# A change to a kernel

A Trainium2 kernel in Tile for eight cores. Each change is traced through the code before it is run; then its result is given, and at the end why.

## The inputs

From the reference program:

~~~python
D_MODEL = 2048
BATCH = 1
SEQ = 256
DEPTH = 1
CTX_LEN = 256
GRID_W = 64
Q_BLOCK = 128
ROPE_THETA = 10000.0
EPS = 1e-6
ADA_CHUNKS = 6
A_HEADS = 16
A_KV_HEADS = 4
A_HEAD_DIM = 128
B_HEADS = 8
B_HEAD_DIM = 64
B_V_DIM = 2 * B_HEAD_DIM
A_Q = A_HEADS * A_HEAD_DIM
A_KV = A_KV_HEADS * A_HEAD_DIM
B_QK = B_HEADS * 2 * B_HEAD_DIM
B_V = B_HEADS * B_V_DIM
KV_WIDTH = 2 * A_KV + B_QK + B_V
IN_WIDTH = KV_WIDTH + A_Q + B_QK + 2 * D_MODEL
D_FF = -(-8 * D_MODEL // (3 * 256)) * 256
kernel_name = "hybrid_gqa_diffattn_prefix_dit_block"
_drawn_inputs = setup_float32
def setup_float32(seed: int = 0) -> dict:
    key = jax.random.key(0)
    ks = jax.random.split(key, 24)
    f32 = jnp.float32
    L = DEPTH
    def w(k, shape, fan_in, s=1.0):
        return jax.random.normal(k, shape, f32) * (s * fan_in ** -0.5)
    def gain(k, shape):
        return 1.0 + 0.05 * jax.random.normal(k, shape, f32)
    return {
        'x': jax.random.normal(ks[0], (BATCH, SEQ, D_MODEL), f32),
        'c': jax.random.normal(ks[1], (BATCH, D_MODEL), f32),
        'ctx': jax.random.normal(ks[2], (BATCH, CTX_LEN, D_MODEL), f32),
        'c_ctx': jax.random.normal(ks[3], (D_MODEL,), f32),
        'w_ada': w(ks[4], (L, D_MODEL, ADA_CHUNKS * D_MODEL), D_MODEL, 0.5),
        'b_ada': 0.02 * jax.random.normal(ks[5], (L, ADA_CHUNKS * D_MODEL), f32),
        'norm1_g': gain(ks[6], (L, D_MODEL)),
        'w_in': w(ks[7], (L, D_MODEL, IN_WIDTH), D_MODEL),
        'q_norm_a': gain(ks[8], (L, A_HEAD_DIM)),
        'k_norm_a': gain(ks[9], (L, A_HEAD_DIM)),
        'q_norm_b': gain(ks[10], (L, B_HEAD_DIM)),
        'k_norm_b': gain(ks[11], (L, B_HEAD_DIM)),
        'lam_q1': 0.1 * jax.random.normal(ks[12], (L, B_HEAD_DIM), f32),
        'lam_k1': 0.1 * jax.random.normal(ks[13], (L, B_HEAD_DIM), f32),
        'lam_q2': 0.1 * jax.random.normal(ks[14], (L, B_HEAD_DIM), f32),
        'lam_k2': 0.1 * jax.random.normal(ks[15], (L, B_HEAD_DIM), f32),
        'subln_g': gain(ks[16], (L, B_V_DIM)),
        'w_br_a': w(ks[17], (L, A_Q, D_MODEL), A_Q),
        'w_br_b': w(ks[18], (L, B_V, D_MODEL), B_V),
        'w_out': w(ks[19], (L, D_MODEL, D_MODEL), D_MODEL),
        'norm2_g': gain(ks[20], (L, D_MODEL)),
        'w_ff_gate': w(ks[21], (L, D_MODEL, D_FF), D_MODEL),
        'w_ff_up': w(ks[22], (L, D_MODEL, D_FF), D_MODEL),
        'w_ff_down': w(ks[23], (L, D_FF, D_MODEL), D_FF),
    }
def setup_float32(seed=0):
    import zlib
    import numpy as np
    out = dict(_drawn_inputs(seed))
    spreads = {}
    factors = {'norm1_g': 8.0,
     'q_norm_a': 8.0,
     'k_norm_a': 8.0,
     'q_norm_b': 8.0,
     'k_norm_b': 8.0,
     'lam_q1': 8.0,
     'lam_k1': 4.166,
     'lam_q2': 64.0,
     'lam_k2': 8.0,
     'subln_g': 7.505,
     'norm2_g': 3.681}
    for name, (base, spread) in spreads.items():
        noise = np.random.default_rng([zlib.crc32(name.encode()), seed]).standard_normal(out[name].shape)
        drawn = base * np.exp(spread * noise) if base else spread * noise
        out[name] = __import__('jax').numpy.asarray(drawn.astype(out[name].dtype))
    for name, factor in factors.items():
        out[name] = (out[name] * factor).astype(out[name].dtype)
    return out
def setup_inputs():
    return {k: jnp.asarray(v).astype(jnp.bfloat16) for k, v in setup_float32(0).items()}
~~~

## The kernel

This version passes the check below. Parts that the changes do not touch are left out, as marked.

~~~python
import math
import numpy as np
import ml_dtypes
import concourse.bass as bass
from concourse import mybir
BF = mybir.dt.bfloat16
F32 = mybir.dt.float32
F16 = mybir.dt.float16
AF = mybir.ActivationFunctionType
ALU = mybir.AluOpType
AX = mybir.AxisListType
C8 = ("core_a", "core_b", "hbm")
EPS = 1e-6
# ... lines 14 to 35 left out
def kernel(tc, ins, outs):
    nc = tc.nc
    V, A, P, T, S = nc.vector, nc.scalar, nc.gpsimd, nc.tensor, nc.sync
    SYNC = mybir.DependencyInfo(mybir.DependencyClass.Sync, mybir.DependencyReason.DATA)
    NOSYNC = mybir.DependencyInfo(mybir.DependencyClass.NoSync, mybir.DependencyReason.DATA)
    hist = []
    def wd(dst, src):
        d = S.dma_start(out=dst, in_=src)
        if len(hist) >= 8:
            tc.add_manual_dep(d.ins, hist[-LIMIT].ins.name, SYNC, reason="bound the loads in flight")
# ... lines 46 to 51 left out
    with tc.sbuf_pool(name="cst", bufs=1) as cst, \
# ... lines 53 to 56 left out
        def bank(name="pb"):
            return psp.tile([128, 512], F32, tag="b", name=name)
        def bankp(name="pp"):
            return ppp.tile([128, 512], F32, tag="p", name=name)
        def bankb(name="pbb"):
# ... lines 62 to 69 left out
        gss = cst.tile([128, 8, 2], F32, name="gss")
        bufA = cst.tile([128, 4112], BF, name="bufA")
        bufO = cst.tile([128, 8, 256], BF, name="bufO")
        bufB = cst.tile([128, 2, 8, 256], BF, name="bufB")
        hbuf = cst.tile([128, 8192], BF, name="hbuf")
        hT = hbuf[:, 0:4096].bitcast(F16).rearrange("p (k n) -> p k n", k=16)
        hcT = hbuf[:, 4096:8192].bitcast(F16).rearrange("p (k n) -> p k n", k=16)
        cg = bufA[:, 0:4096].bitcast(F16).rearrange("p (r k n) -> p r k n", r=8, k=16)
        xg = bufB[:].rearrange("p j r n -> p (j r n)").bitcast(F16).rearrange("p (r k n) -> p r k n", r=8, k=16)
        with tc.collective(replica_groups=GROUPS, shared_outs=[g1[:], gss[:], bufA[:], bufB[:], bufO[:]], sems=16) as cc:
            sem = list(cc.sems)
            def send(dst, src, pat="R p f -> S p R f", form="repeat"):
                s = sem.pop(0)
                inc = cc.remote_dma_broadcast_einops(dst, src, remote_sem=s, **{form: pat})
                return lambda **k: cc.wait_inc(s, inc, acquire=[dst], **k)
            def bcast(*a, block=False, **k):
                send(*a, **k)(block_collective=block)
# ... lines 87 to 90 left out
            tg = tgb[:].rearrange("p (a j n) -> p a j n", a=2, j=2)
            sq2 = cst.tile([128, 2, 256], F32, name="sq2")
# ... lines 93 to 97 left out
            ident = cst.tile([128, 128], BF, name="ident")
            identh = cst.tile([128, 128], F16, name="identh")
            grp = cst.tile([128, 128], F32, name="grp")
            mhalf = cst.tile([128, 16], F32, name="mhalf")
            ones = cst.tile([128, 128], F32, name="ones")
# ... lines 103 to 114 left out
            def warm(n, bk=bankp):
                pw_ = bk("warm")
                for _ in range(n):
                    T.matmul(pw_[:], identh[:], xst[:].rearrange("p i k n -> p (i k n)")[:, 0:512], start=True, stop=True)
# ... lines 119 to 162 left out
            EN = mybir.EngineType
            with tc.manual_schedule(engines={EN.PE, EN.DVE, EN.Activation, EN.Pool, EN.SP}):
# ... lines 165 to 211 left out
                warm(10)
# ... lines 213 to 216 left out
                for d in dB[:4]:
                    tc.add_manual_dep(d.ins, m1_done[-1].ins.name, SYNC, reason="the first exchanges go ahead of the loads")
                wait_x()
                wait_1()
                wait_c = send(cg.rearrange("p r k n -> p r (k n)"), xst[:, 1, :, :].rearrange("p k n -> p (k n)"))
                tc.add_manual_dep(cc.last_trigger.ins, dB[3].ins.name, SYNC, reason="the first loads go ahead of the exchange of ctx")
                V.scalar_tensor_tensor(out=A1[:], in0=g1[:, :, 1, :, :], scalar=1.0,
                                       in1=n1g.rearrange("p (r j) -> p r j", r=8).unsqueeze(3).to_broadcast([128, 8, 2, 2]),
                                       op0=ALU.add, op1=ALU.mult)
                def modulate(hdst, src, cond):
                    for k in range(16):
                        r, j = k // 2, k % 2
                        sca, shi = A1[:, r, j, cond:cond + 1], g1[:, r, 0, j, cond:cond + 1]
                        dst, s_ = hdst[:, k, :].rearrange("p (r n) -> p r n", r=8), src[:, :, k, :]
                        if k % 3 != 2:
                            V.tensor_scalar(out=dst, in0=s_, scalar1=sca, scalar2=shi, op0=ALU.mult, op1=ALU.add)
# ... lines 233 to 240 stand in the diff
                for k in range(0, 16, 4):
                    wd(wgt[ab][:, k:k + 4, :], win[:, k:k + 4, bass.ds(pid * 256 + GT[ab], 256)])
            wd(xo[:], ins["x"][0].rearrange("(t p) c -> p t c", p=128)[:, :, bass.ds(pid * 256, 256)])
            def wload(src, nk, step):
                w = slot()[:, 0:256 * nk].rearrange("p (k c) -> p k c", k=nk)
                for k in range(0, nk, step):
                    wd(w[:, k:k + step, :], src[0].rearrange("(k p) c -> p k c", p=128)[:, k:k + step, :])
                return w
            wbb = wload(ins["w_br_b"], 8, 4)
            wba = wload(ins["w_br_a"], 16, 4)
            for ch in (2, 3, 4):
                wa[ch] = load_ada(ch)
            wot = wload(ins["w_out"], 16, 4)
            qk = cst.tile([128, 2, 5, 128], F16, name="qk")
            kc = cst.tile([128, 2, 2, 128], F16, name="kc")
            vv = cst.tile([128, 4, 2, 128], BF, name="vv")
            kT = cst.tile([128, 2, 512], F16, name="kT")
            qT = cst.tile([128, 4, 256], F16, name="qT")
            P.memset(qT[:, 2:4, :], 0.0)
            oT = cst.tile([128, 3, 256], BF, name="oT")
            def f_tile(n, name):
                return tmp.tile([128, 384], F32, tag="f", bufs=7, name=name)[:, 0:n]
            def sums(parts, n, width, mid=None):
                sj = tmp.tile([128, 384], F32, tag="sj", bufs=2, name="sj")[:, 0:n * width]
                A.activation(sj, parts, AF.Square, scale=width ** -0.5)
                ms = tmp.tile([128, 4], F32, tag="ms", bufs=4, name="ms")
                V.reduce_sum(ms[:, 0:n], sj.rearrange("p (n w) -> p n w", n=n), axis=AX.X)
                V.tensor_scalar(out=ms[:, 0:n], in0=ms[:, 0:n], scalar1=EPS, scalar2=None, op0=ALU.add)
                rr = tmp.tile([128, 4], F32, tag="rr", bufs=6, name="rr")
                if mid is not None:
                    mid()
                P.tensor_tensor(out=rr[:, 0:n], in0=ms[:, 0:n], in1=mhalf[:, 0:n], op=ALU.pow)
                return rr
# ... lines 274 to 286 stand in the diff
                for kv in range(2):
                    pb = bankp("pca")
                    pCA.append(pb)
                    for rt in range(2):
                        for k in range(16):
                            T.matmul(pb[:, 128 * rt:128 * rt + 128], hcT[:, k, 128 * rt:128 * rt + 128],
                                     wA[k][:, 256 + 128 * kv:384 + 128 * kv], start=(k == 0), stop=(k == 15))
                            yield 0.066
                def gate(ab, j, after=None):
                    pg = bankp("pg")
                    for k in range(16):
                        T.matmul(pg[:, 0:256], wgt[ab][:, k, 128 * j:128 * j + 128], hT[:, k, :], start=(k == 0), stop=(k == 15))
                        if k < 15:
                            yield 0.131
                    A.activation(tg[:, ab, j, :], pg[:, 0:256], AF.Tanh, scale=0.5)
                    yield 0.131
                for j in range(2):
                    yield from gate(1, j)
                mvs = [(ch, j, k) for ch in range(2, 5) for j in range(2) for k in range(16)]
                pm = []
                def matvec(n):
                    for _ in range(n):
# ... lines 309 to 311 left out
                        if not pm:
                            pm.append(bankp("pm"))
                        o = 4 * ch + 2 * j
                        T.matmul(pm[0][:, o:o + 2], wa[ch][:, k, 128 * j:128 * j + 128], sc[:, k, :], start=(k == 0), stop=(k == 15))
                for j in range(2):
                    for _ in gate(0, j):
                        matvec(3)
                        yield 0.21
                for ch in range(2, 5):
                    V.tensor_tensor(out=ad[:, ch - 2, :, :], in0=pm[0][:, 4 * ch:4 * ch + 4].rearrange("p (j c) -> p j c", j=2),
# ... lines 322 to 337 stand in the diff
                    for t in range(2):
                        T.transpose(pxo[:, 256 * j + 128 * t:256 * j + 128 * t + 128], xo[:, t, 128 * j:128 * j + 128], ident[:])
                V.tensor_copy(xoT[:].rearrange("p a b -> p (a b)"), pxo[:, 0:512])
                yield 0.131
            G = steps()
            done = [0]
# ... lines 344 to 347 left out
            def fill(us):
                while us > 0:
                    us -= step()
            def fill_to(n):
                while done[0] < n and step() < 9:
                    pass
            class Attn:
                def __init__(self, insts, vidx, bf, bb):
                    self.bf, self.bb = bf, bb
                    self.insts, self.vidx = insts, vidx
                    self.ps, self.nb, self.pr, self.sm, self.rc, self.st = [], [], [], [], {}, {}
                    self.pt, self.po = {}, {}
                def score(self):
                    for qt, inst, rq in self.insts:
                        ps = self.bf("sc")
                        T.matmul(ps[:], qT[:, inst, 128 * qt:128 * qt + 128], kT[:, inst // 2, :], start=True, stop=True)
                        self.ps.append(ps)
                def soft(self, i):
                    rq = self.insts[i][2]
                    nm = tmp.tile([128, 1], F32, tag="nm", bufs=8, name="nm")
                    V.tensor_reduce(out=nm[:], in_=self.ps[i][:], axis=AX.X, op=ALU.max, negate=True)
                    if rq is not None:
                        nb = tmp.tile([128, 1], F32, tag="nb", bufs=8, name="nb")
                        V.tensor_tensor(out=nb[:], in0=nm[:], in1=rq, op=ALU.mult)
                        nm = nb
                    pr = tmp.tile([128, 512], BF, tag="pr", bufs=4, name="pr")
                    sm = tmp.tile([128, 1], F32, tag="sm", bufs=8, name="sm")
                    A.activation(pr[:], self.ps[i][:], AF.Exp, bias=nm[:], scale=1.0 if rq is None else rq, accum_out=sm[:])
                    self.pr.append(pr)
                    self.sm.append(sm)
                def recip(self, i):
                    rc = tmp.tile([128, 1], F32, tag="rc", bufs=8, name="rc")
                    V.reciprocal(rc[:], self.sm[i][:])
                    self.rc[i] = rc
                def trans(self, i):
                    self.pt[i] = self.bb("pT")
                    for m in range(4):
                        T.transpose(self.pt[i][:, m * 128:m * 128 + 128], self.pr[i][:, 128 * m:128 * m + 128], ident[:])
                def copy(self, i, eng):
                    st = tmp.tile([128, 512], BF, tag="st", bufs=4, name="st")
                    (V.tensor_copy if eng is V else A.copy)(st[:], self.pt[i][:, 0:512])
                    self.st[i] = st
                def out(self, i):
                    self.po[i] = self.bf("po")
                    for m in range(4):
                        T.matmul(self.po[i][:, 0:128], self.st[i][:, m * 128:m * 128 + 128], vv[:, m, self.vidx, :], start=(m == 0), stop=(m == 3))
            def attend(B, f, after):
                B.score()
                for i in range(3):
                    B.soft(i)
                fill(f[0])
                B.trans(0)
                B.copy(0, V)
                B.soft(3)
                fill(f[1])
                B.trans(1)
                B.copy(1, V)
                fill(f[2])
                B.trans(2)
                B.copy(2, V)
                B.recip(0)
                B.recip(1)
                B.out(0)
                fill(f[3])
                B.trans(3)
                B.copy(3, A)
                B.out(1)
                after(0)
                fill(f[4])
                B.recip(2)
                B.recip(3)
                B.out(2)
                fill(f[5])
                B.out(3)
                after(1)
            with tc.manual_schedule(engines={EN.PE, EN.DVE, EN.Activation, EN.Pool}):
                pB = [bankp("pb") for _ in range(2)]
                pCB = [bankp("pcb") for _ in range(2)]
                def proj_B(k0, lat):
                    h_, pb, n = (hT, pB, 384) if lat else (hcT, pCB, 256)
                    for k in range(k0, k0 + 4):
                        for rt in range(2):
                            T.matmul(pb[rt][:, 0:n], h_[:, k, 128 * rt:128 * rt + 128], wB[k][:, 0:n], start=(k == 0), stop=(k == 15))
                proj_B(0, 1)
                pgv = [bank("pgv") for _ in range(2)]
                T.matmul(pgv[0][:], onesb[:], gv[:, 0:512], start=True, stop=True)
                T.matmul(pgv[1][:, 0:256], onesb[:], gv[:, 512:768], start=True, stop=True)
                for o, w_, s_ in ((0, 128, 128 ** -0.5), (128, 128, 1.0), (256, 64, 64 ** -0.5), (320, 64, 1.0)):
# ... lines 436 to 441 stand in the diff
                        for i, o in segs:
                            g_ = gq[:, o:o + 2 * half]
                            V.tensor_tensor(out=tb[:, rt, 0, i, :].rearrange("p (h d) -> p h d", h=2), in0=cosv.unsqueeze(1).to_broadcast([128, 2, half]),
                                            in1=g_.rearrange("p (h d) -> p h d", h=2), op=ALU.mult)
                            V.scalar_tensor_tensor(out=tb[:, rt, 1, i, 0:half], in0=sinv, scalar=-1.0, in1=g_[:, half:2 * half], op0=ALU.mult, op1=ALU.mult)
                            V.tensor_tensor(out=tb[:, rt, 1, i, half:2 * half], in0=sinv, in1=g_[:, 0:half], op=ALU.mult)
# ... lines 448 to 451 left out
                V.tensor_tensor(out=lp[:], in0=lv[:, 0:4:2, :], in1=lv[:, 1:4:2, :], op=ALU.mult)
                ls = cst.tile([128, 2], F32, name="ls")
                V.reduce_sum(ls[:], lp[:], axis=AX.X)
                A.activation(ls[:], ls[:], AF.Exp)
                nlam = cst.tile([128, 1], F32, name="nlam")
                V.tensor_tensor(out=nlam[:], in0=ls[:, 1:2], in1=ls[:, 0:1], op=ALU.subtract)
                V.tensor_scalar(out=nlam[:], in0=nlam[:], scalar1=-0.2, scalar2=None, op0=ALU.add)
                tables(TA, 64, 0, ((0, 0), (1, 128)))
                proj_B(4, 1)
                warm(4, bank)
# ... lines 462 to 464 left out
                sjs = [tmp.tile([128, 384], F32, tag="sj", bufs=2, name="sj")[:, 0:256] for _ in range(2)]
# ... lines 466 to 480 left out
                def rows_B(rt):
                    t1 = f_tile(256, "t1").rearrange("p (u s d) -> p u s d", u=2, s=2)
                    t2 = f_tile(256, "t2").rearrange("p (u s d) -> p u s d", u=2, s=2)
                    V.tensor_tensor(out=t1, in0=x4[rt], in1=TB[:, rt, 0, :, :].unsqueeze(2).to_broadcast([128, 2, 2, 64]), op=ALU.mult)
                    for h in range(2):
                        lo, hi = 32 * h, 32 * h + 32
                        so, sh = 32 - 32 * h, 64 - 32 * h
                        V.tensor_tensor(out=t2[:, :, :, lo:hi], in0=x4[rt][:, :, :, so:sh], in1=TB[:, rt, 1, :, lo:hi].unsqueeze(2).to_broadcast([128, 2, 2, 32]), op=ALU.mult)
                    xk = f_tile(128, "xk")
                    V.tensor_tensor(out=xk.rearrange("p (s d) -> p s d", s=2), in0=t1[:, 0, :, :], in1=t2[:, 0, :, :], op=ALU.add)
                    V.tensor_tensor(out=qk[:, rt, 4, :].rearrange("p (s d) -> p s d", s=2), in0=t1[:, 1, :, :], in1=t2[:, 1, :, :], op=ALU.add)
                    xks.append(xk)
                kg = f_tile(256, "kg")
# ... lines 494 to 496 left out
                for rt in range(2):
                    A.copy(vv[:, 2 + rt, 1, :], pB[rt][:, 128:256])
                    A.copy(vv[:, rt, 1, :], pCB[rt][:, 128:256])
                for rt in range(2):
                    V.tensor_tensor(out=kg[:, 128 * rt:128 * rt + 128].rearrange("p (n d) -> p n d", d=64), in0=pCB[rt][:, 0:128].rearrange("p (n d) -> p n d", d=64),
                                    in1=gq[:, 320:384].unsqueeze(1).to_broadcast([128, 2, 64]), op=ALU.mult)
                rms_B(8, 12)
                for s in range(2):
                    A.activation(qk[:, 0, 3, 64 * s:64 * s + 64], xks[0][:, 64 * s:64 * s + 64], AF.Copy, scale=rr[:, s:s + 1])
                V.tensor_tensor(out=kc[:, :, 1, :].rearrange("p r (s d) -> p r s d", s=2), in0=kg.rearrange("p (r s d) -> p r s d", r=2, s=2),
# ... lines 507 to 513 stand in the diff
                for rt in range(2):
                    T.transpose(pk[:, 256 + rt * 128:384 + rt * 128], qk[:, rt, 3, :], identh[:])
                for rt in range(2):
                    T.transpose(pk[:, rt * 128:rt * 128 + 128], kc[:, rt, 1, :], identh[:])
                V.tensor_copy(kT[:, 1, :], pk[:, 0:512])
                A.copy(qT[0:64, 2, :], pk[0:64, 512:768])
                A.copy(qT[64:128, 3, :], pk[64:128, 512:768])
                fill(0.9)
                def rows_A(rt):
                    a3 = pA[rt][:, 0:384].rearrange("p (u d) -> p u d", u=3)
                    if rt:
                        cp = f_tile(384, "cp")
                        A.copy(cp, pA[rt][:, 0:384])
                        a3 = cp.rearrange("p (u d) -> p u d", u=3)
                    t1a = f_tile(384, "t1a").rearrange("p (u d) -> p u d", u=3)
                    t2a = f_tile(384, "t2a").rearrange("p (u d) -> p u d", u=3)
                    V.tensor_tensor(out=t1a[:, 2, :], in0=a3[:, 2, :], in1=TA[:, rt, 0, 1, :], op=ALU.mult)
                    V.tensor_tensor(out=t1a[:, 0:2, :], in0=a3[:, 0:2, :], in1=TA[:, rt, 0, 0:1, :].to_broadcast([128, 2, 128]), op=ALU.mult)
                    for h in range(2):
                        lo, hi = 64 * h, 64 * h + 64
                        so, sh = 64 - 64 * h, 128 - 64 * h
                        V.tensor_tensor(out=t2a[:, 2, lo:hi], in0=a3[:, 2, so:sh], in1=TA[:, rt, 1, 1, lo:hi], op=ALU.mult)
                        V.tensor_tensor(out=t2a[:, 0:2, lo:hi], in0=a3[:, 0:2, so:sh], in1=TA[:, rt, 1, 0:1, lo:hi].to_broadcast([128, 2, 64]), op=ALU.mult)
# ... lines 537 to 551 left out
                def rows_A3(rt, x3, rr):
                    for u in range(3):
                        A.activation(qk[:, rt, u, :], x3[:, u, :], AF.Copy, scale=rr[:, u:u + 1])
                B = Attn([(qt, 2 + s, rr[:, 8 + 2 * qt + s:9 + 2 * qt + s]) for qt in range(2) for s in range(2)], 1, bankp, bankbp)
                def diff(g):
                    V_o = [B.po[2 * g][:, 0:128], B.po[2 * g + 1][:, 0:128]]
                    nl = tmp.tile([128, 1], F32, tag="nl", name="nl")
                    V.tensor_tensor(out=nl[:], in0=B.rc[2 * g + 1][:], in1=nlam[:], op=ALU.mult)
                    o0 = tmp.tile([128, 128], F32, tag="o0", name="o0")
                    A.activation(o0[:], V_o[0], AF.Copy, scale=B.rc[2 * g][:])
                    o1 = tmp.tile([128, 128], F32, tag="o1", name="o1")
                    V.scalar_tensor_tensor(out=o1[:], in0=V_o[1], scalar=nl[:], in1=o0[:], op0=ALU.mult, op1=ALU.add)
                    so = tmp.tile([128, 1], F32, tag="so", name="so")
                    oj = tmp.tile([128, 128], F32, tag="oj", name="oj")
                    A.activation(oj[:], o1[:], AF.Square, scale=128 ** -0.5, accum_out=so[:])
                    return o1, so
                def diff_r(o1, so):
                    V.tensor_scalar(out=so[:], in0=so[:], scalar1=EPS, scalar2=None, op0=ALU.add)
                    ro = tmp.tile([128, 1], F32, tag="ro", name="ro")
                    P.tensor_tensor(out=ro[:], in0=so[:], in1=mhalf[:, 0:1], op=ALU.pow)
                    return o1, ro
                def diff_out(o1, ro):
                    ob = tmp.tile([128, 128], BF, tag="ob", name="ob")
                    V.scalar_tensor_tensor(out=ob[:], in0=o1[:], scalar=ro[:], in1=sg[:], op0=ALU.mult, op1=ALU.mult)
                    return ob
# ... lines 577 to 583 stand in the diff
                        ds.append(rows_A2(0, *a0))
                        ds.append(diff_r(*ds[1]))
                    else:
                        ds.append(diff(1))
                attend(B, (1.2, 0.5, 0.5, 0.5, 0.5, 0.5), after_B)
                d1 = diff_r(*ds[4])
                ob0 = diff_out(*ds[3])
                fill_to(32)
# ... lines 592 to 595 left out
                fill_to(64)
                kg = f_tile(256, "kg")
                sj = tmp.tile([128, 384], F32, tag="sj", bufs=2, name="sj")
                ms = tmp.tile([128, 4], F32, tag="ms", bufs=4, name="ms")
                for rt in range(2):
                    A.activation(sj[:, 0:128], pCA[0][:, 128 * rt:128 * rt + 128], AF.Square, scale=128 ** -0.5, accum_out=ms[:, rt:rt + 1])
                a1 = rows_A2(1, *a1)
                V.tensor_scalar(out=ms[:, 0:2], in0=ms[:, 0:2], scalar1=EPS, scalar2=None, op0=ALU.add)
                rr = tmp.tile([128, 4], F32, tag="rr", bufs=6, name="rr")
                P.tensor_tensor(out=rr[:, 0:2], in0=ms[:, 0:2], in1=mhalf[:, 0:2], op=ALU.pow)
                V.tensor_tensor(out=kg.rearrange("p (n d) -> p n d", d=128), in0=pCA[0][:, 0:256].rearrange("p (n d) -> p n d", d=128),
                                in1=gq[:, 128:256].unsqueeze(1).to_broadcast([128, 2, 128]), op=ALU.mult)
                rows_A3(1, *a1)
                fill_to(64 + 32)
                fill(1.0)
                pob = bankb("pob")
                T.transpose(pob[:, 0:128], ob0[:], ident[:])
                T.transpose(pob[:, 128:256], ob1[:], ident[:])
                A.copy(oT[:, 2, :], pob[:, 0:256])
                wait_o = send(bufO[:], oT[:, 2, :])
                pka = bankh("pka")
                for u in range(3):
                    o = (512, 768, 256)[u]
                    T.transpose(pka[:, o:o + 128], qk[:, 0, u, :], identh[:])
                fill(1.2)
                for u in range(3):
                    o = (640, 896, 384)[u]
                    T.transpose(pka[:, o:o + 128], qk[:, 1, u, :], identh[:])
                V.tensor_tensor(out=kc[:, :, 0, :], in0=kg.rearrange("p (r d) -> p r d", r=2),
                                in1=rr[:, 0:2].unsqueeze(2).to_broadcast([128, 2, 128]), op=ALU.mult)
                A.copy(qT[:, 0:2, :].rearrange("p a b -> p (a b)"), pka[:, 512:1024])
                fill(0.9)
                for rt in range(2):
                    T.transpose(pka[:, rt * 128:rt * 128 + 128], kc[:, rt, 0, :], identh[:])
                V.tensor_copy(kT[:, 0, :], pka[:, 0:512])
# ... lines 631 to 695 stand in the diff
                    T.matmul(prs[:, 128 * t:128 * t + 128], ones[:], drs[:, t, :], start=True, stop=True)
                rBc.append(V.tensor_copy(rB[:], prs[:, 0:256]))
            fg = ins["w_ff_gate"][0].rearrange("(k p) c -> p k c", p=128)
            fu = ins["w_ff_up"][0].rearrange("(k p) c -> p k c", p=128)
            wg0, wg1 = {}, {}
            for k0 in range(0, 16, 4):
                w = slot()[:, 0:3072].rearrange("p (k g c) -> p k g c", k=4, g=2)
# ... lines 703 to 709 left out
            for k0 in range(0, 16, 6):
                n = min(6, 16 - k0)
                w = slot()[:, 0:640 * n].rearrange("p (k g c) -> p k g c", k=n, g=2)
                for a in range(0, n, 2):
                    for gu, f_ in enumerate((fg, fu)):
                        wd(w[:, a:a + 2, gu, :], f_[:, k0 + a:k0 + a + 2, 384:704])
                last_cols.append((k0, n, w))
# ... lines 717 to 734 stand in the diff
                    n = 128 if f < 5 else 64
                    pgt = pb[0][0:n]
                    pup = pb[1] if f < 5 else pb[0][64:128]
                    rb = rB[:] if f < 5 else rB[64:128]
                    bs = tmp.tile([128, 2], F32, tag="bs", bufs=4, name="bs")
                    for i, b_ in enumerate((pgt, pup)):
                        c_ = V.tensor_copy(bs[0:n, i:i + 1], b_[:, 256:257])
                        tc.add_manual_dep(c_.ins, rBc[0].ins.name, NOSYNC, reason="the row scales come first")
                    bg, bu = bs[0:n, 0:1], bs[0:n, 1:2]
                    ta = f_tile(256, "ta")
                    tu = f_tile(256, "tu")
                    V.tensor_tensor(out=ta[0:n], in0=pgt[:, 0:256], in1=rB[0:n], op=ALU.mult)
                    V.tensor_tensor(out=tu[0:n], in0=pup[:, 0:256], in1=rb, op=ALU.mult)
                    sl = f_tile(256, "sl")
                    A.activation(sl[0:n], ta[0:n], AF.Silu, bias=bg)
# ... lines 750 to 760 stand in the diff
                else:
                    c_ = A.copy(wl[:, k0:k0 + n, :, :], w[:, :, :, 256:320])
                tc.add_manual_dep(c_.ins, evs[-1].ins.name, NOSYNC, reason="the earlier columns come first")
            for f in (3, 4, 5):
                ff_ev(ff_mm((f,)))
            wa[5] = load_ada(5)
            ada_mv(wa[5], 5, [ad[:, 3, j, :] for j in range(2)])
            gB = cst.tile([128, 256], F32, name="gB")
            xnat = cst.tile([128, 2, 256], BF, name="xnat")
            pgB = bank("pgB")
            for j in range(2):
                dgt = tmp.tile([128, 128], F32, tag="o0", name="dgt")
                V.tensor_scalar(out=dgt[:], in0=identf[:], scalar1=ad[:, 3, j, 0:1], scalar2=None, op0=ALU.mult)
                T.matmul(pgB[:, 128 * j:128 * j + 128], ones[:], dgt[:], start=True, stop=True)
            V.tensor_copy(gB[:], pgB[:, 0:256])
# ... lines 776 to 782 stand in the diff
                w = slot()[:, 0:4096].rearrange("p (k c) -> p k c", k=2)
                for kk in range(2):
                    k = 2 * g + kk
                    for h in range(2):
                        cs_ = slice(1024 * h, 1024 * h + 1024)
                        if k < 5:
                            wd(w[:, kk, cs_], ins["w_ff_down"][0, 128 * k:128 * k + 128, cs_])
                        else:
                            wd(w[0:64, kk, cs_], ins["w_ff_down"][0, 640:704, cs_])
                            wd(w[64:128, kk, cs_], ins["w_ff_down"][0, 576:640, cs_])
                wdn.append(w)
            pT = hbuf[:, 4096:8192].rearrange("p (t s n) -> p t s n", t=2, s=8)
            fin = cst.tile([128, 2, 256], BF, name="fin")
            bo = bufA[:, 0:4096].rearrange("p (t r b) -> p t r b", t=2, r=8)
            for t in range(2):
                for c in range(4):
                    pd = (bank if c % 2 else bankp)("pd")
                    for k in range(6):
                        T.matmul(pd[:], act[:, k, 128 * t:128 * t + 128], wdn[k // 2][:, k % 2, 512 * c:512 * c + 512], start=(k == 0), stop=(k == 5))
                    o = pT[:, t, 2 * c:2 * c + 2, :].rearrange("p s n -> p (s n)")
                    V.tensor_copy(o[:, 0:256], pd[:, 0:256])
                    A.copy(o[:, 256:512], pd[:, 256:512])
                bcast(bufB[:, t, :, :], pT[:, t, :, :], pat="R p S f -> S p R f", form="rearrange")
# ... lines 806 to 813 left out
            for t in range(2):
                d = S.dma_start(out=outs[0][0, 128 * t:128 * t + 128, :].rearrange("p (r b) -> p r b", r=8), in_=bo[:, t, :, :])
                if t == 0:
                    tc.add_manual_dep(d.ins, cc.last_trigger.ins.name, NOSYNC, reason="the last exchange goes first")
~~~

## The check

Each version is built for the chip and then run in the instruction-level simulator with its race detector on. The run must end, and the outputs must be finite and agree with the reference within bounds. A version can fail by a data race, a semaphore race, a deadlock, NaN or inf, wrong values, a read of memory that it has not written, or a refusal by the build. The simulator fills memory that was never written with NaN and refuses most reads of bytes that still belong to an earlier tile. Tile gives a tile its slot at its first write; tiles of one tag take their slots in the order in which the code first writes them, while other ready work may be reordered; a deadlock over slots is found when the kernel is built.

## Change 1, to the kernel above

~~~diff
--- before.py
+++ after.py
@@ -233,8 +233,6 @@
                         else:
                             A.activation(dst, s_, AF.Identity, bias=shi, scale=sca)
                 modulate(hT, xg, 0)
-                wait_c()
-                modulate(hcT, cg, 1)
             load_wi(SEGA, wA, 512, ((0, 8), (8, 8)), 4)
             wgt = [slot()[:, 0:4096].rearrange("p (k c) -> p k c", k=16) for _ in range(2)]
             for ab in (1, 0):
@@ -274,13 +272,13 @@
             ad = cst.tile([128, 4, 2, 2], F32, name="ad")
             gm = cst.tile([128, 2], F32, name="gm")
             A2 = cst.tile([128, 2], F32, name="A2")
-            xso = cst.tile([128, 2, 257], BF, name="xso")
+            xso = [cst.tile([128, 2, 128 + t], BF, name="xso") for t in range(2)]
             xoT = cst.tile([128, 2, 256], BF, name="xoT")
             pA, pCA, pbb, mbs = [], [], [], []
             def steps():
                 for rt in range(2):
                     pA.append(bank("pa"))
-                for rt, ks in ((0, range(0, 12)), (1, range(0, 4)), (0, range(12, 16)), (1, range(4, 16))):
+                for rt, ks in ((0, range(0, 8)), (1, range(0, 8)), (0, range(8, 16)), (1, range(8, 16))):
                     for k in ks:
                         T.matmul(pA[rt][:], hT[:, k, 128 * rt:128 * rt + 128], wA[k][:, 0:512], start=(k == 0), stop=(k == 15))
                         yield 0.263
@@ -322,16 +320,18 @@
                                     in1=svT[:, 50 + ch:57 + ch:6].unsqueeze(2).to_broadcast([128, 2, 2]), op=ALU.add)
                 V.tensor_scalar(out=gm[:], in0=ad[:, 0, :, 0], scalar1=0.5, scalar2=None, op0=ALU.mult)
                 V.scalar_tensor_tensor(out=A2[:], in0=ad[:, 2, :, 0], scalar=1.0, in1=svT[:, 48:50], op0=ALU.add, op1=ALU.mult)
-                V.tensor_copy(xso[:, :, 256], ad[:, 1, :, 0])
+                V.tensor_copy(xso[1][:, :, 128], ad[:, 1, :, 0])
                 for _ in range(2):
                     pbb.append(bankp("pbb"))
-                for j in range(2):
-                    for r in range(8):
-                        T.matmul(pbb[j][:, 0:256], wbb[:, r, 128 * j:128 * j + 128], bufO[:, r, :], start=(r == 0), stop=(r == 7))
-                        yield 0.131
-                for j in range(2):
+                for t in range(2):
+                    for j in range(2):
+                        for r in range(8):
+                            T.matmul(pbb[t][:, 128 * j:128 * j + 128], wbb[:, r, 128 * j:128 * j + 128], bufO[:, r, 128 * t:128 * t + 128], start=(r == 0), stop=(r == 7))
+                            yield 0.066
+                for t in range(2):
                     mb = f_tile(256, "mb")
-                    V.scalar_tensor_tensor(out=mb[:], in0=tg[:, 1, j, :], scalar=1.0, in1=pbb[j][:, 0:256], op0=ALU.add, op1=ALU.mult)
+                    V.scalar_tensor_tensor(out=mb.rearrange("p (j n) -> p j n", j=2), in0=tg[:, 1, :, 128 * t:128 * t + 128], scalar=1.0,
+                                           in1=pbb[t][:, 0:256].rearrange("p (j n) -> p j n", j=2), op0=ALU.add, op1=ALU.mult)
                     mbs.append(mb)
                 pxo = bankb("pxo")
                 for j in range(2):
@@ -436,6 +436,8 @@
                     V.tensor_scalar(out=gq[:, o:o + w_], in0=pgv[0][:, o:o + w_], scalar1=s_, scalar2=None, op0=ALU.mult)
                 A.activation(sg[:], pgv[0][:, 384:512], AF.Copy, scale=0.8)
                 TB = cst.tile([128, 2, 2, 2, 64], F32, name="TB")
+                wait_c()
+                modulate(hcT, cg, 1)
                 def tables(tb, half, base, segs):
                     for rt in range(2):
                         cosv, sinv = rope[:, rt, base:base + half], rope[:, rt, base + half:base + 2 * half]
@@ -507,7 +509,7 @@
                                 in1=rr[:, 4:8].rearrange("p (r s) -> p r s", r=2).unsqueeze(3).to_broadcast([128, 2, 2, 64]), op=ALU.mult)
                 V.tensor_tensor(out=qk[:, 1, 3, :].rearrange("p (s d) -> p s d", s=2), in0=xks[1].rearrange("p (s d) -> p s d", s=2),
                                 in1=rr[:, 2:4].unsqueeze(2).to_broadcast([128, 2, 64]), op=ALU.mult)
-                fill(5.4)
+                fill(4.6)
                 pk = bankh("pkb")
                 for rt in range(2):
                     T.transpose(pk[:, 512 + rt * 128:640 + rt * 128], qk[:, rt, 4, :], identh[:])
@@ -577,7 +579,7 @@
                 ds = []
                 def after_B(g):
                     if g == 0:
-                        fill_to(20)
+                        fill_to(24)
                         ds.append(rows_A(0))
                         ds.append(diff(0))
                         a0 = rows_A1(0, *ds[0])
@@ -631,65 +633,108 @@
                 A.copy(vv[:, 0:2, 0, :], pCA[1][:, 0:256].rearrange("p (r d) -> p r d", r=2))
                 fill(0.6)
                 wait_o(block_collective=True)
-                B = Attn([(qt, hd, None) for hd in range(2) for qt in range(2)], 0, bank, bankb)
-                def heads(hd):
+                B = Attn([(qt, hd, None) for qt in range(2) for hd in range(2)], 0, bank, bankb)
+                def heads(qt):
                     poa = bankb("poa")
                     oas = []
-                    for qt in range(2):
+                    for hd in range(2):
                         oa = tmp.tile([128, 128], BF, tag="oa", bufs=4, name="oa")
-                        V.tensor_scalar(out=oa[:], in0=B.po[2 * hd + qt][:, 0:128], scalar1=B.rc[2 * hd + qt][:], scalar2=None, op0=ALU.mult)
+                        if hd == 0:
+                            V.tensor_scalar(out=oa[:], in0=B.po[2 * qt + hd][:, 0:128], scalar1=B.rc[2 * qt + hd][:], scalar2=None, op0=ALU.mult)
+                        else:
+                            A.activation(oa[:], B.po[2 * qt + hd][:, 0:128], AF.Copy, scale=B.rc[2 * qt + hd][:])
                         oas.append(oa)
-                    fill(0.7)
-                    for qt in range(2):
-                        T.transpose(poa[:, 128 * qt:128 * qt + 128], oas[qt][:], ident[:])
-                    V.tensor_copy(oT[:, hd, :], poa[:, 0:256])
-                    bcast(bufA[:, 2048 * hd:2048 * hd + 2048].rearrange("p (r b) -> p r b", r=8), oT[:, hd, :])
-                attend(B, (1.2, 0.6, 0.6, 0.6, 0.6, 0.6), heads)
+                    fill(0.3)
+                    for hd in range(2):
+                        T.transpose(poa[:, 128 * hd:128 * hd + 128], oas[hd][:], ident[:])
+                    V.tensor_copy(oT[:, qt, :], poa[:, 0:256])
+                    bcast(bufA[:, 2048 * qt:2048 * qt + 2048].rearrange("p (r b) -> p r b", r=8), oT[:, qt, :])
+                B.score()
+                for i in range(3):
+                    B.soft(i)
+                fill(0.8)
+                B.trans(0)
+                B.copy(0, V)
+                fill(0.4)
+                B.trans(1)
+                B.copy(1, V)
+                B.soft(3)
+                B.recip(0)
+                B.recip(1)
+                B.out(0)
+                fill(0.3)
+                B.out(1)
+                fill(0.2)
+                B.trans(2)
+                heads(0)
+                B.copy(2, V)
+                fill(0.3)
+                B.trans(3)
+                B.copy(3, A)
+                B.recip(2)
+                B.recip(3)
+                B.out(2)
+                fill(0.5)
+                B.out(3)
+                heads(1)
                 fill_to(10000)
-                mg = cst.tile([128, 2, 256], BF, name="mg")
-                pba = [bank("pba") for _ in range(2)]
-                bA = bufA[:, 0:4096].rearrange("p (a r b) -> p a r b", a=2, r=8)
-                for hd in range(2):
+                mg = cst.tile([128, 2, 2, 128], BF, name="mg")
+                xn_ = cst.tile([128, 2, 2, 128], BF, name="xnew")
+                bA = bufA[:, 0:4096].rearrange("p (t r h n) -> p t r h n", t=2, r=8, h=2)
+                bB = bufB[:].rearrange("p t r (j n) -> p t r j n", j=2)
+                bx = [bufA[:, 0:2048].rearrange("p (r j c) -> p r j c", r=8, j=2), bufA[:, 2048:4112].rearrange("p (r j c) -> p r j c", r=8, j=2)]
+                def merge(t):
+                    pba = bank("pba")
                     for j in range(2):
                         for r in range(8):
-                            T.matmul(pba[j][:, 0:256], wba[:, 2 * r + hd, 128 * j:128 * j + 128], bA[:, hd, r, :], start=(hd == 0 and r == 0), stop=(hd == 1 and r == 7))
-                        if hd == 1:
-                            ma = f_tile(256, "ma")
-                            V.scalar_tensor_tensor(out=ma[:], in0=tg[:, 0, j, :], scalar=1.0, in1=pba[j][:, 0:256], op0=ALU.add, op1=ALU.mult)
-                            V.tensor_tensor(out=mg[:, j, :], in0=ma[:], in1=mbs[j][:], op=ALU.add)
-                            bcast(bufB[:, j, :, :], mg[:, j, :])
-                warm(8)
-            xn_ = cst.tile([128, 2, 256], BF, name="xnew")
-            pw = [bank("pw") for _ in range(2)]
-            bx = bufA[:].rearrange("p (j r b) -> p j r b", j=2, r=8)
-            for jj in range(2):
-                for j in range(2):
-                    for r in range(8):
-                        T.matmul(pw[j][:, 0:256], wot[:, 2 * r + jj, 128 * j:128 * j + 128], bufB[:, jj, r, :], start=(jj == 0 and r == 0), stop=(jj == 1 and r == 7))
-                    if jj == 1:
-                        V.scalar_tensor_tensor(out=xn_[:, j, :], in0=pw[j][:, 0:256], scalar=gm[:, j:j + 1], in1=xoT[:, j, :], op0=ALU.mult, op1=ALU.add)
-                        V.tensor_scalar(out=xso[:, j, 0:256], in0=xn_[:, j, :], scalar1=A2[:, j:j + 1], scalar2=None, op0=ALU.mult)
-                        bcast(bx[:, j, :, :], xso[:, j, :])
-                        sent5 = cc.last_trigger
-                        lastx = A.activation(sq2[:, j, :], xn_[:, j, :], AF.Square, scale=2048 ** -0.5)
-            pss = bank("pss")
-            for t in range(2):
-                for j in range(2):
-                    T.matmul(pss[:, t:t + 1], sq2[:, j, 128 * t:128 * t + 128], ones[:, 0:1], start=(j == 0), stop=(j == 1))
-            ssl = cst.tile([128, 2], F32, name="ssl")
-            V.tensor_copy(ssl[:], pss[:, 0:2])
-            bcast(gss[:], ssl[:])
-            ss2 = cst.tile([128, 2], F32, name="ss2")
-            V.reduce_sum(ss2[:], gss[:].rearrange("p r t -> p t r"), axis=AX.X)
-            V.tensor_scalar(out=ss2[:], in0=ss2[:], scalar1=EPS, scalar2=None, op0=ALU.add)
-            rs2 = cst.tile([128, 2], F32, name="rs2")
-            P.tensor_tensor(out=rs2[:], in0=ss2[:], in1=mhalf[:, 0:2], op=ALU.pow)
+                            for hd in range(2):
+                                T.matmul(pba[:, 128 * j:128 * j + 128], wba[:, 2 * r + hd, 128 * j:128 * j + 128], bA[:, t, r, hd, :],
+                                         start=(r == 0 and hd == 0), stop=(r == 7 and hd == 1))
+                    ma = f_tile(256, "ma")
+                    V.scalar_tensor_tensor(out=ma.rearrange("p (j n) -> p j n", j=2), in0=tg[:, 0, :, 128 * t:128 * t + 128], scalar=1.0,
+                                           in1=pba[:, 0:256].rearrange("p (j n) -> p j n", j=2), op0=ALU.add, op1=ALU.mult)
+                    V.tensor_tensor(out=mg[:, t, :, :].rearrange("p j n -> p (j n)"), in0=ma, in1=mbs[t], op=ALU.add)
+                    bcast(bufB[:, t, :, :], mg[:, t, :, :].rearrange("p j n -> p (j n)"))
+                sent5 = []
+                def out_proj(t):
+                    pw = bankp("pw")
+                    for j in range(2):
+                        for jj in range(2):
+                            for r in range(8):
+                                T.matmul(pw[:, 128 * j:128 * j + 128], wot[:, 2 * r + jj, 128 * j:128 * j + 128], bB[:, t, r, jj, :],
+                                         start=(jj == 0 and r == 0), stop=(jj == 1 and r == 7))
+                    xs = xso[t]
+                    for j in range(2):
+                        V.scalar_tensor_tensor(out=xn_[:, t, j, :], in0=pw[:, 128 * j:128 * j + 128], scalar=gm[:, j:j + 1], in1=xoT[:, j, 128 * t:128 * t + 128],
+                                               op0=ALU.mult, op1=ALU.add)
+                        A.activation(xs[:, j, 0:128], xn_[:, t, j, :], AF.Copy, scale=A2[:, j:j + 1])
+                    bcast(bx[t].rearrange("p r j c -> p r (j c)"), xs[:].rearrange("p j c -> p (j c)"))
+                    sent5.append(cc.last_trigger)
+                    A.activation(sq2[:, :, 128 * t:128 * t + 128], xn_[:, t, :, :], AF.Square, scale=2048 ** -0.5)
+                merge(0)
+                merge(1)
+                out_proj(0)
+                out_proj(1)
             identf = cst.tile([128, 128], F32, name="identf")
             P.tensor_copy(identf[:], ident[:])
             drs = cst.tile([128, 2, 128], F32, name="drs")
             rB = cst.tile([128, 256], F32, name="rB")
             rBc = []
-            def make_rB():
+            def row_sums():
+                pss = bank("pss")
+                for t in range(2):
+                    for j in range(2):
+                        T.matmul(pss[:, t:t + 1], sq2[:, j, 128 * t:128 * t + 128], ones[:, 0:1], start=(j == 0), stop=(j == 1))
+                ssl = cst.tile([128, 2], F32, name="ssl")
+                V.tensor_copy(ssl[:], pss[:, 0:2])
+                bcast(gss[:], ssl[:])
+                ss2 = cst.tile([128, 2], F32, name="ss2")
+                V.reduce_sum(ss2[:], gss[:].rearrange("p r t -> p t r"), axis=AX.X)
+                V.tensor_scalar(out=ss2[:], in0=ss2[:], scalar1=EPS, scalar2=None, op0=ALU.add)
+                rs2 = cst.tile([128, 2], F32, name="rs2")
+                P.tensor_tensor(out=rs2[:], in0=ss2[:], in1=mhalf[:, 0:2], op=ALU.pow)
+                return rs2
+            def make_rB(rs2):
                 prs = bank("prs")
                 for t in range(2):
                     V.tensor_scalar(out=drs[:, t, :], in0=identf[:], scalar1=rs2[:, t:t + 1], scalar2=None, op0=ALU.mult)
@@ -717,18 +762,18 @@
                 for k in range(n):
                     wg1[k0 + k] = w[:, k, :, :]
             for d in hist[n0:n0 + 4]:
-                tc.add_manual_dep(d.ins, sent5.ins.name, SYNC, reason="the exchange of the rows goes ahead of the loads")
+                tc.add_manual_dep(d.ins, sent5[0].ins.name, SYNC, reason="the exchange of the rows goes ahead of the loads")
             V.memset(act[64:128, 5, :], 0.0)
-            korder = [2 * r for r in range(8)] + [2 * r + 1 for r in range(8)]
-            def ff_mm(fts):
+            def ff_mm(fts, mid=None):
                 pg = {f: [(bank if f in (2, 5) else bankp)("pgu") for _ in range(2 if f < 5 else 1)] for f in fts}
-                for half in range(2):
+                for t in range(2):
                     for f in fts:
                         for gu, pb in enumerate(pg[f]):
-                            for i in range(8):
-                                k = korder[half * 8 + i]
+                            for k in range(16):
                                 lh = wg0[k][:, gu, 128 * f:128 * f + 128] if f < 3 else wg1[k][:, gu, 128 * f - 384:128 * f - 256] if f < 5 else wl[:, k, :, :].rearrange("p a b -> p (a b)")
-                                T.matmul(pb[:, 0:257], lh, bx[:, half, i, :], start=(half == 0 and i == 0), stop=(half == 1 and i == 7))
+                                T.matmul(pb[:, 128 * t:256 + t - 128 * (1 - t)], lh, bx[t][:, k // 2, k % 2, :], start=(k == 0), stop=(k == 15))
+                    if t == 0 and mid is not None:
+                        mid()
                 return pg
             def ff_ev(pg):
                 for f, pb in pg.items():
@@ -750,11 +795,11 @@
                     ev = V.scalar_tensor_tensor(out=act[0:n, f, :], in0=tu[0:n], scalar=bu, in1=sl[0:n], op0=ALU.add, op1=ALU.mult)
                     evs.append(ev)
             evs = []
-            pg = ff_mm((0, 1))
-            pg2 = ff_mm((2,))
-            make_rB()
+            rs2 = []
+            with tc.manual_schedule(engines={EN.PE}):
+                pg = ff_mm((0, 1, 2), mid=lambda: rs2.append(row_sums()))
+                make_rB(rs2[0])
             ff_ev(pg)
-            ff_ev(pg2)
             for i, (k0, n, w) in enumerate(last_cols):
                 if i % 2:
                     c_ = V.tensor_copy(wl[:, k0:k0 + n, :, :], w[:, :, :, 256:320])
@@ -776,7 +821,7 @@
             pxn = bankb("pxn")
             for t in range(2):
                 for j in range(2):
-                    T.transpose(pxn[:, 256 * t + 128 * j:256 * t + 128 * j + 128], xn_[:, j, 128 * t:128 * t + 128], ident[:])
+                    T.transpose(pxn[:, 256 * t + 128 * j:256 * t + 128 * j + 128], xn_[:, t, j, :], ident[:])
             V.tensor_copy(xnat[:].rearrange("p a b -> p (a b)"), pxn[:, 0:512])
             wdn = []
             for g in range(3):
~~~

### Trace

1. Hunks in order:
 - Hunk 1 drops `wait_c()` and `modulate(hcT, cg, 1)` from the first manual block.
 - Hunk 2 replaces one `xso` tile in `cst` by a list of two, and reorders the `pA` chunks.
 - Hunk 3 moves the `ad` column to `xso[1][:, :, 128]`, and splits `pbb`/`mb` by t.
 - Hunk 4 re-inserts the wait and the modulate after `TB`.
 - Hunks 5 and 6 change fill amounts.
 - Hunk 7 reorders heads by qt, unrolls attend, and adds `merge(t)`, `out_proj(t)` and `row_sums`, touching bufA, bufB, gss, the PSUM tags of bank/bankp/bankb, `mg` and `xn_`.
 - Hunk 8 makes `ff_mm` run t-major with a `mid` callback.
 - Hunk 9 puts PE under a manual schedule there.
 - Hunk 10 re-indexes `xn_` in the last transposes.

2. Moved modulate. Does any reader of `hcT` come before its new writer? `proj_B(0, 1)` stands ahead of it and picks `(hT, pB, 384)`, so it does not read `hcT`. The printed `pCA` matmuls are in `steps()`, after the `pA` ones, and printed fills begin after line 462. Lines 462 to 464 are left out, but they stand after the modulate. `cg` is bufA[0:4096]; the next printed remote write there is in `heads`, after `wait_o(block_collective=True)`. Each core sends bufO only after B attention, whose `kT[:, 1, :]` came from `pCB`, hence from `hcT`. The write is therefore behind the reads on all cores.

3. `pA` chunks. Group rt=0 opens at k=0, runs to 7, rt=1 runs 0..7, then rt=0 resumes at 8. Does a `start` of one clear the other's bits? The two are separate `bank("pa")` tiles of 2 KiB, so each has its own bank. By the Trainium skill on PSUM, `first_mm` clears only the bank of its output. Each sum still gets k=0..15.

4. `pbb[t]`. Columns 128j..128j+127, j=0 complete (r=0..7) before j=1 starts. The start for j=1 clears bits over the bank but leaves data, and nothing accumulates onto j=0 afterwards. `mb` is (j n) for token half t, matching `tg[:, 1, :, 128*t...]`. Values agree with the later `mbs[t]` use.

5. `xso`. The new line is `xso = [cst.tile([128, 2, 128 + t], BF, name="xso") for t in range(2)]`. Sizes are 2*128*2 = 512 bytes and 2*129*2 = 516 bytes per partition. `cst` has `bufs=1`. Do these two tiles have two slots or one? No `tag=` is passed, so the tag falls back to the name, and both calls carry the one name `xso`; tiles of one tag share `bufs` slots sized to the largest. That gives one slot for both. Elsewhere in the printed `cst` code each tile has a name of its own, so single-slot sharing there never arises.

6. The order of first writes. In `steps()`: `V.tensor_copy(xso[1][:, :, 128], ad[:, 1, :, 0])`. This is the first write of either tile, so `xso[1]` takes the slot. `fill_to(10000)` exhausts the generator before `merge(0)` at the latest. The first write of `xso[0]` is in `out_proj(0)`: `A.activation(xs[:, j, 0:128], xn_[:, t, j, :], AF.Copy, ...)`. It needs the slot that `xso[1]` holds.

7. When is `xso[1]` released? After all its accessors. Those are the copy, then in `out_proj(1)` two `A.activation(xs[:, j, 0:128], ...)` with j=0 and 1, then the `bcast(bx[1]..., xs[:]...)`. Can `out_proj(1)` run before `out_proj(0)`? The calls stand in order, `out_proj(0)` then `out_proj(1)`, at the indentation of the `with tc.manual_schedule(engines={EN.PE, EN.DVE, EN.Activation, EN.Pool})` block. The Activation engine is kept in written order there. So ACT must issue the write of `xso[0]` first, that write needs the release of `xso[1]`, and the release needs ACT instructions standing behind it. The cycle closes with no exit.

8. Would the slot order be otherwise if slots went by the `tile()` call? Slots go by first write, and the only early write is to `xso[1]`. Nothing writes `xso[0]` before `out_proj(0)`. The old single tile of 257 columns had no such partner, so its early column write was harmless.

9. Remaining places: exchange reuse. `merge(0)` reads bufA[0:2048] and broadcasts bufB[:, 0]; `out_proj(0)` needs bufB[:, 0] from all eight cores, each sent after its own `merge(0)`, so writing `bx[0]` = bufA[0:2048] is behind every reader. `bx[1]` is 2048 + 8*2*129 = 4112, the exact end of bufA, and follows all `merge(1)`. Number of exchanges: two heads, two merges, two rows, one gss, as before, so the sixteen semaphores suffice equally.

10. `ff_mm` columns: t=0 gives `0 : 256-128` = 0:128; t=1 gives 128:257, matching 129 columns of `bx[1]`. The t=1 start clears bits over the bank after the t=0 sum has stopped, so the t=0 data stays. `mid` places `pss` while two `bank` tiles of f=2 are live; the old order held `prs` with those two, so the third bank exists. Column 256 carries the bias product as before.

11. `heads(0)` takes `poa` from bankb while `pT[2]` is live, uncopied. If that tag had one slot this would be another slot cycle; its count is on left-out lines, so nothing is concluded. `xn_[:, t, j, :]` in the last transposes matches what `out_proj` writes.

12. Ranking: the shared `xso` slot holds on every schedule because ACT order is fixed, and is met while the kernel is being built, before any value or race could be seen. No other printed change shows a fault. The expected outcome is a deadlock over slots: `xso[0]` waiting for `xso[1]`, whose last uses stand behind `xso[0]`.

Verdict before the run: it deadlocks (chance of passing: 5 in 100).

### Result

The version deadlocked.

~~~text
concourse.bass_interp.DeadlockException: Deadlock detected!
Tile xso_392 (needed by I-1316, InstActivation from kernel.py::710) is waiting for a slot of tag 'xso' (without tag= or offset=, a tile's tag is its name) of pool 'cst' (bufs=1); all of that tag's slots are held by xso_393.
If the tiles on a line above must be live at the same time, raise bufs= for their tag or give some of them another tag.
Core 0, ins I-1318, InstActivation from kernel.py::710 deadlocked waiting for instruction I-1316, InstActivation from kernel.py::710 to start in instruction I-1318
Core 0, ins I-1319, InstRemoteDMABroadcastHostgenTriggerAnt from kernel.py::83 deadlocked waiting for instruction I-1316, InstActivation from kernel.py::710 to complete in instruction I-1319
Core 0, ins I-1319, InstRemoteDMABroadcastHostgenTriggerAnt from kernel.py::83 deadlocked waiting for instruction I-1318, InstActivation from kernel.py::710 to complete in instruction I-1319
Core 0, ins I-1320, InstRemoteWaitInc from kernel.py::84 deadlocked waiting for instruction I-1319, InstRemoteDMABroadcastHostgenTriggerAnt from kernel.py::83 to complete in instruction I-1320
Core 0, ins I-1321, InstActivation from kernel.py::713 deadlocked waiting for instruction I-1318, InstActivation from kernel.py::710 to start in instruction I-1321
Core 0, ins I-1356, InstActivation from kernel.py::710 deadlocked waiting for instruction I-1321, InstActivation from kernel.py::713 to start in instruction I-1356
Core 0, ins I-1358, InstActivation from kernel.py::710 deadlocked waiting for instruction I-1356, InstActivation from kernel.py::710 to start in instruction I-1358
~~~

## Trying a fix

Steps 5 to 7 found this fault. The message's `xso_392`, needed by I-1316 at kernel.py::710, is `xso[0]`; the holder `xso_393` is `xso[1]`, whose later uses, such as I-1356, stand behind I-1316. Each tile needs its own slot, so the names must differ.

~~~diff
--- before.py
+++ after.py
@@ -273,5 +273,5 @@
             gm = cst.tile([128, 2], F32, name="gm")
             A2 = cst.tile([128, 2], F32, name="A2")
-            xso = [cst.tile([128, 2, 128 + t], BF, name="xso") for t in range(2)]
+            xso = [cst.tile([128, 2, 128 + t], BF, name=f"xso{t}") for t in range(2)]
             xoT = cst.tile([128, 2, 256], BF, name="xoT")
             pA, pCA, pbb, mbs = [], [], [], []
~~~

With two names there are two tags, so `xso[0]` no longer waits for `xso[1]` and the Activation order has no cycle. The cost is one more slot of about 512 bytes per partition in `cst`, whose total rests on left-out lines. The deadlock may have hidden a second fault: `poa` taken beside a live `pT`, the PSUM tiles of `ff_mm` with `pss` and `prs`, or a race in the halved exchanges. Chance of passing: 77 in 100.

The patched version passed the check.

The names need not differ: a separate `tag=` for each tile, or two slots for their one tag, would also have given each its own slot. The pass confirms that the shared slot was the fault and that no second fault showed behind it in the simulator; the patched version was not run on a chip. The patch cures the fault for the check: the two halves get a slot each, the split by t stays whole, and only one more slot in `cst` is spent. The other hunks passed together and were not tested one by one.

## Why change 1 failed

The deciding rule stands in the message: without `tag=` or `offset=`, a tile's tag is its name, and the tiles of one tag share that tag's `bufs` slots, here one. Before the change `xso` was a single tile of 257 columns, so its early column write and its later row writes went to the same tile and none waited for a slot.

On a chip. The build stops while the instructions are being ordered, so no program exists and nothing reaches a chip.

The trace in hindsight. Steps 5 to 7 decided it, and they hold. The message confirms the shared slot, its holder and the queue of Activation instructions; that the held ones include later uses of `xso[1]` is read from the code.

The sizes recount: 2*128*2 = 512 and 2*129*2 = 516 bytes, and 2048 + 8*2*129 = 4112.

Step 11 left open whether `poa` beside an uncopied `pT` could be another slot cycle, resting on left-out lines; the patched version keeps those lines, so it deadlocks on none. Steps 2 and 9, on the reuse of bufA, are borne out in the simulator by that pass.

To carry over. When one tile is split into a list of tiles, check that each gets its own name or tag, or that `bufs` covers all that are live at once. If not, check which is written first and whether any of its uses must come after the other's first write, through a dependency or on an engine kept in written order.
